# A change to a kernel

A Trainium2 kernel in Tile for eight cores. Each change is traced through the code before it is run; then its result is given, and at the end why.

## The inputs

From the reference program:

~~~python
D_MODEL = 1024
BATCH = 1
SEQ = 256
DEPTH = 2
POOL_WINDOWS = (2, 4, 8, 16)
N_POOL_GROUPS = 4
POOL_GROUP_DIM = 64
POOL_WIDTH = N_POOL_GROUPS * POOL_GROUP_DIM
DIFF_HEADS = 6
DIFF_HEAD_DIM = 64
DIFF_V_DIM = 2 * DIFF_HEAD_DIM
DIFF_QK = 2 * DIFF_HEADS * DIFF_HEAD_DIM
DIFF_WIDTH = DIFF_HEADS * DIFF_V_DIM
DIFF_QBLOCK = 128
CONV_CH = 256
CONV_WIDTH = 31
MOBA_HEADS = 6
MOBA_HEAD_DIM = 128
MOBA_WIDTH = MOBA_HEADS * MOBA_HEAD_DIM
MOBA_BLOCK = 256
MOBA_TOPK = 3
MOBA_QCHUNK = 16
MIX_WIDTH = POOL_WIDTH + DIFF_WIDTH
AB_IN = POOL_WIDTH + 2 * DIFF_QK + DIFF_WIDTH
CD_IN = 2 * CONV_CH + 3 * MOBA_WIDTH
D_FF = -(-8 * D_MODEL // (3 * 256)) * 256
N_AB = (DEPTH + 1) // 2
N_CD = DEPTH // 2
EPS = 1e-6
NEG = -1e30
kernel_name = "hybrid_pool_diffattn_conformer_moba_trunk"
_drawn_inputs = setup_float32
def setup_float32(seed: int = 0) -> dict:
    key = jax.random.key(0)
    ks = jax.random.split(key, 20)
    f32 = jnp.float32
    def nrm(k, shape, s):
        return jax.random.normal(k, shape, f32) * s
    return {
        "x": nrm(ks[0], (BATCH, SEQ, D_MODEL), 1.0),
        "norm_mix_g": 1.0 + nrm(ks[1], (DEPTH, D_MODEL), 0.02),
        "norm_ffn_g": 1.0 + nrm(ks[2], (DEPTH, D_MODEL), 0.02),
        "norm_final_g": 1.0 + nrm(ks[3], (D_MODEL,), 0.02),
        "ab_w_in": nrm(ks[4], (N_AB, D_MODEL, AB_IN), D_MODEL ** -0.5),
        "ab_w_out": nrm(ks[5], (N_AB, MIX_WIDTH, D_MODEL), MIX_WIDTH ** -0.5),
        "pool_w": nrm(ks[6], (N_AB, N_POOL_GROUPS, POOL_GROUP_DIM, POOL_GROUP_DIM), POOL_GROUP_DIM ** -0.5),
        "pool_scale": 1.0 + nrm(ks[7], (N_AB, POOL_WIDTH), 0.02),
        "diff_lambda": nrm(ks[8], (N_AB, 4, DIFF_HEAD_DIM), 0.1),
        "diff_subln_g": 1.0 + nrm(ks[9], (N_AB, DIFF_V_DIM), 0.02),
        "cd_w_in": nrm(ks[10], (N_CD, D_MODEL, CD_IN), D_MODEL ** -0.5),
        "cd_w_out": nrm(ks[11], (N_CD, MIX_WIDTH, D_MODEL), MIX_WIDTH ** -0.5),
        "conv_w": nrm(ks[12], (N_CD, CONV_WIDTH, CONV_CH), CONV_WIDTH ** -0.5),
        "conv_b": nrm(ks[13], (N_CD, CONV_CH), 0.02),
        "conv_ln_g": 1.0 + nrm(ks[14], (N_CD, CONV_CH), 0.02),
        "conv_ln_b": nrm(ks[15], (N_CD, CONV_CH), 0.02),
        "ffn_w_gate": nrm(ks[16], (DEPTH, D_MODEL, D_FF), D_MODEL ** -0.5),
        "ffn_w_up": nrm(ks[17], (DEPTH, D_MODEL, D_FF), D_MODEL ** -0.5),
        "ffn_w_down": nrm(ks[18], (DEPTH, D_FF, D_MODEL), D_FF ** -0.5),
    }
def setup_float32(seed=0):
    import zlib
    import numpy as np
    out = dict(_drawn_inputs(seed))
    spreads = {}
    factors = {'norm_ffn_g': 3.253,
     'norm_final_g': 3.013,
     'pool_scale': 7.182,
     'diff_subln_g': 3.933,
     'conv_b': 5.781,
     'conv_ln_g': 8.0,
     'conv_ln_b': 8.0}
    for name, (base, spread) in spreads.items():
        noise = np.random.default_rng([zlib.crc32(name.encode()), seed]).standard_normal(out[name].shape)
        drawn = base * np.exp(spread * noise) if base else spread * noise
        out[name] = __import__('jax').numpy.asarray(drawn.astype(out[name].dtype))
    for name, factor in factors.items():
        out[name] = (out[name] * factor).astype(out[name].dtype)
    return out
def setup_inputs():
    return {k: jnp.asarray(v).astype(jnp.bfloat16) for k, v in setup_float32(0).items()}
~~~

## The kernel

This version passes the check below. Parts that the changes do not touch are left out, as marked.

~~~python
import numpy as np
import ml_dtypes
import concourse.bass as bass
from concourse import mybir
AF = mybir.ActivationFunctionType
ALU = mybir.AluOpType
AX = mybir.AxisListType
BF = mybir.dt.bfloat16
F32 = mybir.dt.float32
ALL = ("core_a", "core_b", "hbm")
EPS = 1e-6
WINDOWS = (2, 4, 8, 16)
def input_shard_spec():
    return {
        "ab_w_out": (None, None, ALL),
        "cd_w_out": (None, None, ALL),
    }
def _bf(a):
    return np.ascontiguousarray(a.astype(ml_dtypes.bfloat16))
def _consts():
    i = np.arange(128)
    ident = np.eye(128, dtype=np.float32)
    mask = np.where(i[None, :] <= i[:, None], 0.0, -1e30).astype(np.float32)
    c1 = _bf(np.concatenate([ident, mask], axis=1))
    bands = []
    s, t = i[:, None], i[None, :]
    for w in WINDOWS:
        inside = ((t - s) >= 0) & ((t - s) < w)
        first = np.where(inside, 1.0 / np.minimum(t + 1, w), 0.0) - ident
        own = np.where(inside, 1.0 / w, 0.0) - ident
        prev = np.where((t + 128 - s) < w, 1.0 / w, 0.0)
        bands += [first, own, prev]
    cband = _bf(np.concatenate(bands, axis=1))
    p, m = np.arange(128)[:, None], np.arange(64)[None, :]
    tok = (p % 16) == (m // 4)
    sel = [tok & (m % 4 == c) for c in range(4)] + [tok & (p // 16 == 2 * (m % 4) + e) for e in (0, 1)]
    j = np.arange(64)
    same = (j[:, None] // 4 == j[None, :] // 4).astype(np.float32)
    spread = (np.arange(4)[:, None] == (j[None, :] % 4)).astype(np.float32)
    return dict(c1=c1, cband=cband, sel=_bf(np.concatenate(sel, axis=1).astype(np.float32)),
                same=np.ascontiguousarray(same), spread=_bf(spread))
LAND = 1.5
START = (3.5, 4.3)
LOADED = {"win0": (6.5, 9.0), "lam_r": (8.4, 0.0), "vr2": (9.0, 9.5), "bands": (0.0, 9.3), "pw": (0.0, 9.4), "xc": (9.5, 9.8)}
YIELD, AHEAD = 1.2, 40
AT = {"y0": (16.1, 20.9), "h0": (19.0, 24.9), "h0s": (19.1, 25.2), "r0": (28.6, 37.8),
      "n0": (31.3, 40.6), "n0s": (31.4, 41.0), "y1": (42.8, 56.1), "h1": (45.3, 58.6),
      "h1s": (45.8, 59.1), "r1": (54.5, 67.8)}
def kernel(tc, ins, outs):
    nc = tc.nc
    groups = [list(range(8))]
    pid = nc.partition_id()
    cst = {k: nc.inline_tensor(v, name="cst_" + k) for k, v in _consts().items()}
    x = ins["x"][0]
    out = outs[0][0]
    from contextlib import ExitStack
    with ExitStack() as es:
        pool = es.enter_context(tc.sbuf_pool(name="sbuf", bufs=1))
        psum = es.enter_context(tc.psum_pool(name="psum", bufs=1))
        names = ["y0", "h0", "r0", "n0", "y1", "h1"]
        land = {(n, X): pool.tile([128, 8, 128], BF, name=f"l_{n}_{X}") for n in names for X in (0, 1)}
        for X in (0, 1):
            land["o", X] = pool.tile([64, 8, 256], BF, name=f"l_o_{X}")
            land["e", X] = pool.tile([128, 128], BF, name=f"l_e_{X}")
            land["r1", X] = pool.tile([128, 1024], BF, name=f"l_r1_{X}")
            for n in ("h0", "n0", "h1"):
                land[n + "s", X] = pool.tile([128, 8, 1], F32, name=f"l_{n}s_{X}")
        land["first", 0] = pool.tile([128, 8, 1], F32, name="l_first")
        xt = [pool.tile([128, 1024], BF, name=f"x{X}") for X in (0, 1)]
        c1 = pool.tile([128, 256], BF, name="c1")
        vr = pool.tile([8, 128], BF, name="vr")
        nc.sync.dma_start(out=xt[0][:], in_=x[0:128, :])
        nc.scalar.dma_start(out=vr[:], in_=ins["norm_mix_g"][0].rearrange("(k p) -> k p", p=128))
        nc.scalar.dma_start(out=c1[:], in_=cst["c1"][:, :])
        nc.sync.dma_start(out=xt[1][:], in_=x[128:256, :])
        keys = list(land)
        with tc.collective(replica_groups=groups, shared_outs=[land[k][:] for k in keys], sems=len(keys)) as cc:
            sem = dict(zip(keys, cc.sems))
            order = {mybir.EngineType.PE, mybir.EngineType.Activation, mybir.EngineType.DVE, mybir.EngineType.Pool,
                     mybir.EngineType.SP}
            def prog(role):
                with tc.manual_schedule(engines=order):
                    _role(nc, cc, sem, land, pool, psum, ins, cst, xt, c1, vr, x, out, pid, role)
            with tc.If(pid >= 2) as a0:
                prog(2)
            with a0.Else():
                with tc.If(pid == 0) as a1:
                    prog(0)
                with a1.Else():
                    prog(1)
class _A:
    def __init__(self, ap, key):
        self.ap, self.key = ap, key
        self.dtype = ap.dtype
    @property
    def shape(self):
        return self.ap.shape
    def __getitem__(self, i):
        return _A(self.ap[i], self.key)
    def __getattr__(self, name):
        call = getattr(self.ap, name)
        return lambda *args, **kw: _A(call(*args, **kw), self.key)
def _raw(v):
    return v.ap if isinstance(v, _A) else v
class _Op:
    __slots__ = ("id", "eng", "dur", "reads", "writes", "emit", "est", "land", "mark")
class _Stream:
    def __init__(self, gen):
        self.gen, self.pend = gen, []
class _Sched:
    def __init__(self):
        self.free, self.wrote, self.read, self.sent = {}, {}, {}, {}
        self.cur, self.n = None, 0
        self.hop, self.again = {}, {}
        self.marks, self.recent, self.gates = [], [], 0
        self.touch = {}
        self.pe = self.fill = None
        self.share = 0.0
    def add(self, eng, dur, writes, reads, emit, land=None, mark=None):
        op = _Op()
        op.id, op.eng, op.dur, op.emit, op.land = self.n, eng, dur, emit, land
        self.n += 1
        op.mark = mark
        op.writes, op.reads = set(writes), set(reads) - set(writes)
        if self.cur is None:
            self.place(op)
        else:
            self.cur.pend.append(op)
            for k in op.writes | op.reads:
                self.touch.setdefault(k, []).append(op)
    def lag(self, a, b):
        if b == "send":
            return 0.0
        return self.again.get(a, 0.0) if a == b else self.hop.get(a, 0.0)
    def ready(self, op, wrote, read):
        t = 0.0
        for k in op.reads | op.writes:
            w = wrote.get(k)
            if w is not None and (w[1] != op.eng or k in op.reads):
                t = max(t, w[0] + self.lag(w[1], op.eng))
        for k in op.writes:
            for e, r in read.get(k, {}).items():
                if e != op.eng:
                    t = max(t, r + self.lag(e, op.eng))
        return t
    def note(self, op, end, wrote, read):
        for k in op.writes:
            wrote[k] = (end, op.eng)
            read[k] = {}
        for k in op.reads:
            read[k] = dict(read.get(k, {}))
            read[k][op.eng] = max(read[k].get(op.eng, 0.0), end)
    def landing(self, op, end):
        if op.land is None:
            return end
        return max(end + LAND, AT.get(op.land[0], (0, 0))[op.land[1]])
# ... lines 157 to 175 left out
    def blocked(self, op):
        for k in op.reads | op.writes:
            for o in self.touch[k]:
                if o.id >= op.id:
                    break
                if k in o.writes or k in op.writes:
                    return True
        return False
    @staticmethod
    def burst(ops, gap):
        end = ops[0].est
        for op in ops:
            if op.est > end + gap:
                break
            end = op.est + op.dur
        return end
    def fits(self, t, mine, first):
        end = self.burst(mine, 0.02)
        late = end - first[0].est
        return late <= YIELD * max(self.burst(first, end - t) - t, 0.0)
    def due(self, op, t, heads):
        if any(o.eng != "dma" for k in op.writes for o in self.touch[k]):
            return True
        return not any(t - 0.2 < o.est < t + op.dur for h in heads for o in h.get("send", ()))
    def run(self, gens, loader):
        streams = [_Stream(g) for g in gens] + [_Stream(None)]
        self.cur = streams[-1]
        for _ in loader:
            pass
        while True:
            for st in streams:
                while st.gen is not None and len(st.pend) < AHEAD:
                    self.cur, n = st, len(st.pend)
                    if next(st.gen, self) is self:
                        st.gen = None
                    if len(st.pend) == n:
                        break
                self.cur = None
            if not any(st.pend for st in streams):
                if all(st.gen is None for st in streams):
                    return
                continue
            wrote, read = dict(self.wrote), dict(self.read)
            heads, cands = [None] * len(streams), []
            for i, st in sorted(enumerate(streams), key=lambda s: s[1].gen is not None or s[0] < len(gens)):
                free, head = {}, {}
                for op in st.pend:
                    t = max(self.ready(op, wrote, read), free.get(op.eng, self.free.get(op.eng, 0.0)))
                    if op.eng == "send":
                        t = self.ready(op, wrote, read)
                    op.est = t
                    free[op.eng] = t + op.dur
                    self.note(op, t + op.dur + 1.5 if op.eng == "dma" else self.landing(op, t + op.dur), wrote, read)
                    if op.eng not in head:
                        head[op.eng] = []
                        if not self.blocked(op):
                            cands.append((t, i, op))
                    head[op.eng].append(op)
                heads[i] = head
            now = min((t for t, _, op in cands if op.eng != "dma"), default=0.0)
            for i, (t, j, op) in enumerate(cands):
                if op.eng == "dma":
                    op.est = max(t, now)
                    cands[i] = (op.est, j, op)
            cands.sort(key=lambda c: (c[0], c[2].eng != "dma", c[1]))
            pick = None
            for t, i, op in cands:
                if op.eng == "send" or (self.due(op, t, heads) if op.eng == "dma" else all(self.fits(t, heads[i][op.eng], h[op.eng]) for h in heads[:i] if op.eng in h)):
                    pick = (i, op)
                    break
            i, op = pick or cands[0][1:]
            streams[i].pend.remove(op)
            for k in op.reads | op.writes:
                self.touch[k].remove(op)
            self.place(op)
def _size(v):
    n = 1
    for d in v.shape[1:]:
        n *= d
    return n
class _Timed:
    def __init__(self, sched, eng, kind):
        self.sched, self.eng, self.kind = sched, eng, kind
    def cost(self, name, out, args, kw):
# ... lines 260 to 262 left out
        ins = [v for k, v in (*enumerate(args), *kw.items()) if isinstance(v, _A) and k != "accum_out"]
        big = [v for v in ins if _size(v) > 1]
        if self.kind == "ACT":
            return 0.052 + 0.00083 * n + 0.093 * (len(ins) - 1 + ("accum_out" in kw))
        if self.kind == "Pool":
            return 0.505 if kw.get("op") == ALU.pow else 0.05 + 0.002 * n
        if not ins:
            return 0.01 + 0.00104 * n
        if not big:
            return 0.07 + 0.06 * (len(ins) - (1 if name in ("tensor_scalar", "tensor_copy", "reciprocal") else 2) > 0)
        narrow = all(v.dtype == BF for v in ins[:1] + [out])
        psum = [v for v in big if str(v.key).startswith("bank")]
        per = 0.00104
        if name == "tensor_reduce":
            n = max(_size(v) for v in big)
        elif name in ("tensor_copy", "tensor_scalar"):
            if not any(v.dtype == F32 for v in psum):
                per = 0.00026 if narrow and not psum and name == "tensor_scalar" else 0.00052
        elif name == "tensor_tensor" and narrow and not psum and len(out.shape) == 2:
            per = 0.00052
        return 0.066 + per * n + 0.06 * (len(ins) - len(big))
    def __getattr__(self, name):
        call = getattr(self.eng, name)
        def timed(out, *args, **kw):
            dur = self.cost(name, out, args, kw)
            vals = [*args, *kw.values()]
            writes = [v.key for v in (out, kw.get("accum_out")) if v is not None]
            reads = [v.key for v in vals if isinstance(v, _A)]
            mark = None
            if not str(out.key).startswith("bank") and len(out.shape) == 2 and out.shape[1] >= 8:
                mark = out[0:1, 0:8]
            self.sched.add(self.eng, dur, writes, reads,
                           lambda: call(_raw(out), *map(_raw, args), **{k: _raw(v) for k, v in kw.items()}), mark=mark)
        return timed
def _role(nc, cc, sem, land, pool, psum, ins, cst, xt, c1, vr, x, out, pid, role):
    attn = role == 2
    ck = _Sched()
    PE = _Timed(ck, nc.tensor, "PE")
    ck.hop = {nc.tensor: 0.197, nc.vector: 0.16, nc.scalar: 0.16, nc.gpsimd: 0.07}
    ck.again = {nc.vector: 0.06}
    mm, T = PE.matmul, PE.transpose
    ck.pe = nc.tensor
    ck.free[nc.tensor] = 1.6 if attn else 8.7
    ck.free["dma"] = 13.0 if attn else 10.0
    act = _Timed(ck, nc.scalar, "ACT").activation
    V = _Timed(ck, nc.vector, "DVE")
    G = _Timed(ck, nc.gpsimd, "Pool")
    nc.scalar.preload_act_table_set("exp_and_others")
    def sb(shape, dtype, name):
        if name in LOADED:
            ck.wrote[name] = (LOADED[name][0 if attn else 1], None)
        return _A(pool.tile(shape, dtype, name=name), name)
    banks = [[_A(psum.tile([128, 512], F32, name=f"bank{X}{i}"), f"bank{X}{i}") for i in range((4, 3)[X])] for X in (0, 1)]
    turn = [0, 0]
    def acc(X):
        turn[X] = (turn[X] + 1) % (len(banks[X]) - 1)
        return banks[X][turn[X] + 1]
    def tr(X):
        return acc(X)[:].bitcast(BF)
    def st(X):
        return banks[X][0]
    xt = [_A(t, f"x{X}") for X, t in enumerate(xt)]
    for X in (0, 1):
        ck.wrote[f"x{X}"] = (START[X], None)
    c1, vr = _A(c1, "c1"), _A(vr, "vr")
    land = {k: _A(t, k) for k, t in land.items()}
    idle = psum.tile([128, 512], F32, name="idle")
    ident, mask = c1[:, 0:128], c1[:, 128:256]
    def own(src):
        return src[:, bass.ds(pid * 128, 128)] if attn else src[:, role * 128:(role + 1) * 128]
    def ld(dst, src):
        if isinstance(dst, _A) and ck.cur is None:
            nc.sync.dma_start(out=dst.ap, in_=src)
            return
        load = isinstance(dst, _A)
        def emit():
            if load and ck.marks:
                m = ck.marks[-1]
                ck.marks.clear()
                ck.gates += 1
                nc.sync.dma_start(out=pool.tile([1, 8], m.dtype, name=f"gate{ck.gates}")[:], in_=m.ap)
            nc.sync.dma_start(out=_raw(dst), in_=_raw(src))
        ck.add("dma", _size(dst) * 256 / 2e5 + 0.1 if load else 0.2, [dst.key] if load else [], [] if load else [src.key], emit)
    def rows(src, k0, k1):
        return src[k0 * 128:k1 * 128, :].rearrange("(k p) f -> p k f", p=128)
    w0, w1 = ins["ab_w_in"][0], ins["cd_w_in"][0]
    NW0 = 384 if attn else 128
    NW1 = 384 if attn else 512
    win = [sb([128, 8, NW0], BF, "win0"), sb([128, 8, NW1], BF, "win1")]
    def load_win(l, k0, k1, js=(0, 1, 2)):
        w = (w0, w1)[l]
        if not attn:
            ld(win[l][:, k0:k1, :], rows(w[:, role * 128:(role + 1) * 128] if l == 0 else w[:, 0:512], k0, k1))
            return
        base = (256, 512)[l]
        for j in js:
            ld(win[l][:, k0:k1, j * 128:(j + 1) * 128], rows(w[:, bass.ds(pid * 128 + (base + j * 768 - 256), 128)], k0, k1))
    wo = [sb([128, 8, 128], BF, f"wo{l}") for l in (0, 1)]
    NF = 384 if attn else 256
    if attn:
        first_unit = nc.s_assert_within(pid * 384 - 256, 512, 2432, skip_runtime_bounds_check_because="on cores 2 to 7 only")
    def hidden(j, n):
        return bass.ds(first_unit + j, n) if attn else slice(role * 256 + j, role * 256 + j + n)
    wg = [sb([128, 8, NF], BF, f"wg{l}") for l in (0, 1)]
    wu = [sb([128, 8, NF], BF, f"wu{l}") for l in (0, 1)]
    wd = [sb([128, NF // 128, 1024], BF, f"wd{l}") for l in (0, 1)]
    def load_wo(l):
        for k in (0, 4):
            ld(wo[l][:, k:k + 4, :], rows(ins[("ab_w_out", "cd_w_out")[l]][0], k, k + 4))
    def load_gu(t, name, l, k, n):
        ld(t[l][:, k:k + n, :], rows(ins[name][l][:, hidden(0, NF)], k, k + n))
    NV = 4 if attn else 74
    if attn:
        load_win(0, 0, 4, (0, 1))
        load_win(0, 4, 8, (0, 1))
        load_win(0, 0, 8, (2,))
    else:
        load_win(0, 0, 4)
        load_win(0, 4, 8)
    vr2 = sb([NV, 128], BF, "vr2")
    if attn:
        lam_r = sb([128, 256], BF, "lam_r")
        ld(lam_r[:], ins["diff_lambda"][0].flatten().partition_broadcast(128))
    else:
        bands = sb([128, 2, 3, 128], BF, "bands")
        ld(bands[:], cst["cband"][:, role * 768:(role + 1) * 768].rearrange("p (g k t) -> p g k t", g=2, k=3))
        pw = sb([128, 128], BF, "pw")
        G.memset(pw[:], 0.0)
        for g in (0, 1):
            ld(pw[g * 64:(g + 1) * 64, g * 64:(g + 1) * 64], ins["pool_w"][0, 2 * role + g])
        for r0, n in ((4, "pool_scale"), (6, "conv_b"), (8, "conv_ln_g"), (10, "conv_ln_b")):
            ld(vr2[r0:r0 + 2, :], ins[n][:, :].rearrange("a (k p) -> (a k) p", p=128))
        ld(vr2[12:74, :], ins["conv_w"][0].rearrange("a (k p) -> (a k) p", p=128))
    ld(vr2[0:1, :], own(ins["norm_ffn_g"][0:1, :]))
    ld(vr2[1:2, :], own(ins["norm_mix_g"][1:2, :]))
    ld(vr2[2:3, :], own(ins["norm_ffn_g"][1:2, :]))
    ld(vr2[3:4, :], ins["diff_subln_g"][:, :])
    xc = sb([128, 2, 128], BF, "xc")
    ld(xc[:], (x[:, bass.ds(pid * 128, 128)] if attn else x[:, role * 128:(role + 1) * 128]).rearrange("(k p) f -> p k f", p=128))
    load_wo(0)
    for k in (0, 4):
        load_gu(wg, "ffn_w_gate", 0, k, 4)
    sel = sb([128, 6, 64], BF, "sel")
    same = sb([64, 64], F32, "same")
    spread = sb([4, 64], BF, "spread")
    g4 = sb([4, 256], BF, "g4")
    ld(spread[:], cst["spread"][:, :])
    ld(g4[:], ins["norm_final_g"][:].rearrange("(c f) -> c f", f=256))
    def loader():
        for l in (0, 1):
            if l == 1:
                for k in range(0, 8, 4):
                    for j in range(3) if attn else (0,):
                        load_win(1, k, k + 4, (j,))
                        yield
                load_wo(1)
                yield
                for k in range(0, 8, 2):
                    load_gu(wg, "ffn_w_gate", 1, k, 2)
                    yield
            for k in range(0, 8, 2):
                load_gu(wu, "ffn_w_up", l, k, 2)
                yield
            for j in range(NF // 128):
                ld(wd[l][:, j, :], ins["ffn_w_down"][l][hidden(j * 128, 128), :])
                yield
        ld(same[:], cst["same"][:, :])
        ld(sel[:], cst["sel"][:, :].rearrange("p (c m) -> p c m", c=6))
        yield
    ones = sb([128, 128], BF, "ones")
# ... lines 433 to 438 left out
    vec = sb([128, 8], F32, "vec")
    vec2 = sb([128, NV], F32, "vec2")
    gf = sb([64, 256], F32, "gf")
    h = [sb([128, 128], F32, f"h{X}") for X in (0, 1)]
    if attn:
        qz = [sb([128, 2, 128], BF, f"qz{X}") for X in (0, 1)]
        for X in (0, 1):
            V.memset(qz[X][:], 0.0)
        gsub = sb([128, 1], F32, "gsub")
        nlam = sb([128, 1], F32, "nlam")
    else:
        diag = [sb([128, 36, 128], BF, "diag0"), sb([128, 26, 128], BF, "diag1")]
        wh = sb([128, 62], BF, "wh")
        centre = sb([128, 3, 128], BF, "centre")
        lnh = sb([128, 4], F32, "lnh")
        V.memset(centre[:], -1.0 / 256)
    def send(key, src, **pat):
        dst = land[key][:].ap
        def emit():
            inc = cc.remote_dma_broadcast_einops(dst, src.ap, remote_sem=sem[key], **pat)
            cc.wait_inc(sem[key], inc, acquire=[dst])
        ck.add("send", 0.0, [land[key].key], [src.key], emit, land=key)
    def gather(n, X, src):
        send((n, X), src, repeat="R p f -> S p R f")
    ck.fill = lambda: nc.tensor.matmul(idle[:], ones.ap[:], frow.ap[:], start=True, stop=True)
    def fill():
        ck.add(nc.tensor, 0.25, [], ["ones", "frow"], ck.fill)
    gather("first", 0, mhalf[:, 0:1])
    def powh(m, tag):
        yield
        r = sb([128, 1], F32, tag)
        G.tensor_tensor(r[:], m, mhalf[:], op=ALU.pow)
        yield
        return r
    def setup():
        if attn:
            for _ in range(5):
                fill()
        vp = tr(0)
        T(vp[:, 0:8], vr[:], ident[0:8, 0:8])
        V.tensor_copy(vec[:], vp[:, 0:8])
        V.tensor_copy(identf[:], ident)
        yield
        if attn:
            lp = sb([128, 2, 64], F32, "lp")
            lr = lam_r[:].rearrange("p (a b c) -> p a b c", a=2, b=2)
            V.tensor_tensor(lp[:], lr[:, :, 0, :], lr[:, :, 1, :], op=ALU.mult)
            ls = sb([128, 2], F32, "ls")
            V.tensor_reduce(ls[:], lp[:], axis=AX.X, op=ALU.add)
            le = sb([128, 2], F32, "le")
            act(le[:], ls[:], AF.Exp)
            V.scalar_tensor_tensor(nlam[:], le[:, 1:2], -0.2, le[:, 0:1], op0=ALU.add, op1=ALU.subtract)
    def setup2(X):
        vp = tr(X)
        T(vp[:, 0:NV], vr2[:], ident[0:NV, 0:NV])
        V.tensor_copy(vec2[:], vp[:, 0:NV])
        yield
        for i in (0, 1):
            xcp = tr(X)
            T(xcp[:, 0:128], xc[:, i, :], ident)
            act(h[i][:], xcp[:, 0:128], AF.Copy)
        if attn:
            V.tensor_scalar(gsub[:], vec2[:, 3:4], 0.8, None, op0=ALU.mult)
            return
        V.tensor_scalar(wh[:], vec2[:, 12:74], 0.5, None, op0=ALU.mult)
        V.tensor_scalar(centre[:, 1, :], ident, -1.0 / 256, None, op0=ALU.add)
        V.tensor_scalar(lnh[:], vec2[:, 8:12], 0.5, None, op0=ALU.mult)
    ready = []
    def diags():
        while not ready:
            yield
        def some(eng, j, n):
            d, o = (diag[0], 0) if j < 36 else (diag[1], 36)
            eng.tensor_tensor(d[:, j - o:j - o + n, :], ident.unsqueeze(1).to_broadcast([128, n, 128]),
                              wh[:, j:j + n].unsqueeze(2).to_broadcast([128, n, 128]), op=ALU.mult)
        for i in range(13):
            some(G, 36 + 2 * i, 2)
            if i < 12:
                some(V, 3 * i, 3)
            yield
    def gains():
        gp = acc(1)
        mm(gp[0:64, 0:256], spread[:], g4[:], start=True, stop=True)
        act(gf[:], gp[0:64, 0:256], AF.Copy)
        yield
    kT, vS, qTs = {}, {}, [None, None]
    xT, uS = [None, None], [None, None]
    first = ((64, 0), (0, 64))
    def publish(n, X, p, col, last=False):
        hg = sb([128, 128], BF, f"hg_{n}{X}")
        V.tensor_scalar(hg[:], p, vec2[:, col:col + 1], None, op0=ALU.mult)
        gather(n, X, hg[:])
        yield
        sq = sb([128, 128], BF, f"sq_{n}{X}")
        act(sq[:], p, AF.Square)
        yield
        ss = acc(X)
        mm(ss[:, 0:1], sq[:], ones[:, 0:1], start=True, stop=True)
        yield
        s1 = sb([128, 1], F32, f"ss_{n}{X}")
        V.tensor_copy(s1[:], ss[:, 0:1])
        gather(n + "s", X, s1[:])
        yield
        if last:
            hb = sb([128, 128], BF, f"hb{X}")
            act(hb[:], p, AF.Copy)
            yield
            t = tr(X)
            T(t[:, 0:128], hb[:], ident)
            yield
            hT = h[X] = sb([128, 128], BF, f"hT{X}")
            act(hT[:], t[:, 0:128], AF.Copy)
            send(("e", X), hT[:], rearrange="R (S t) f -> S (R t) f")
        else:
            V.tensor_copy(h[X][:], p)
    def half_rstd(n, X):
        j = sb([128, 8], F32, f"rj_{n}{X}")
        m = sb([128, 1], F32, f"rm_{n}{X}")
        V.tensor_scalar(j[:], land[n + "s", X][:].rearrange("p r b -> p (r b)"), 4.0 / 1024, 4.0 * EPS,
                        op0=ALU.mult, op1=ALU.add, accum_out=m[:])
        return (yield from powh(m[:], f"rr_{n}{X}"))
    def l0_pre(X):
# ... lines 561 to 577 left out
        return (yield from powh(m[:], f"xr{X}"))
    def qkv(X, src, l, rstd, qscale, kscale):
        w = win[l]
        p, pv = acc(X), acc(X)
# ... lines 582 to 614 left out
    def probs(X, subs, res):
# ... lines 616 to 630 left out
        for u in reversed(range(subs)):
            P = sb([128, nk], BF, f"P{subs}{u}{X}")
# ... lines 633 to 636 left out
    def transposed(a, X, tag):
        n = X + 1
        t = tr(X)
        for j in range(n):
            T(t[:, j * 128:(j + 1) * 128], a[:, j * 128:(j + 1) * 128], ident)
        yield
        o = sb([128, n, 128], BF, tag)
        V.tensor_copy(o[:].rearrange("p a b -> p (a b)"), t[:, 0:n * 128])
        yield
        return o
    def l0_attn(X):
# ... lines 648 to 687 left out
        yT = sb([128, 128], BF, f"yT0{X}")
        V.tensor_scalar(yT[:], t[:, 0:128], gsub[:], None, op0=ALU.mult)
        gather("y0", X, yT[:])
    def l0_pool(X):
        r = yield from l0_pre(X)
        if X == 0:
            yield from setup2(X)
            ready.append(True)
        p = acc(X)
        for k in range(8):
            mm(p[:, 0:128], xT[X][:, k, :], win[0][:, k, :], start=(k == 0), stop=(k == 7))
        yield
        u = uS[X] = sb([128, 128], BF, f"u{X}")
        V.tensor_scalar(u[:], p[:, 0:128], r[:], None, op0=ALU.mult)
        yield
        while uS[0] is None:
            yield
        dT = st(X)
        for g in (0, 1):
            cols = slice(g * 64, (g + 1) * 64)
            if X == 0:
                mm(dT[cols, 0:128], uS[0][:, cols], bands[:, g, 0, :], start=True, stop=True)
            else:
                mm(dT[cols, 0:128], uS[0][:, cols], bands[:, g, 2, :], start=True, stop=False)
                mm(dT[cols, 0:128], uS[1][:, cols], bands[:, g, 1, :], start=False, stop=True)
        yield
        d = sb([128, 128], BF, f"dT{X}")
        V.tensor_copy(d[:], dT[:, 0:128])
        yield
        yp = acc(X)
        mm(yp[:, 0:128], pw[:], d[:], start=True, stop=True)
        yield
        yT = sb([128, 128], BF, f"yT0{X}")
        V.tensor_scalar(yT[:], yp[:, 0:128], vec2[:, 4 + role:5 + role], None, op0=ALU.mult)
        gather("y0", X, yT[:])
        ck.share = 0.6
    def out_proj(X, l):
        p = st(X)
        mm(p[:, 0:128], identf[:], h[X][:], start=True, stop=False)
        Y = land[f"y{l}", X]
        for k in range(8):
            if l == 1 and X == 0 and k < 2:
                for i in (0, 1):
                    o = first[i][0]
                    mm(p[:, o:o + 64], wo[l][:, k, :], Y[:, i, k * 64:(k + 1) * 64], start=False, stop=False)
                continue
            if l == 1 and k < 2:
                rhs = Y[:, 0:2, k * 64:(k + 1) * 64]
                o = p[:, 0:128].rearrange("p (a b) -> p a b", a=2)
            else:
                rhs, o = Y[:, k, :], p[:, 0:128]
            mm(o, wo[l][:, k, :], rhs, start=False, stop=(k == 7))
        yield
        yield from publish(f"h{l}", X, p[:, 0:128], 0 if l == 0 else 2, last=(l == 1))
    def ffn(X, l):
        n = f"h{l}"
        H = land[n, X]
        g, u = acc(X), acc(X)
        for k in range(8):
            mm(g[:, 0:NF], H[:, k, :], wg[l][:, k, :], start=(k == 0), stop=(k == 7))
            if k % 4 == 3:
                yield
# ... lines 750 to 752 left out
        for k in range(8):
            mm(u[:, 0:NF], H[:, k, :], wu[l][:, k, :], start=(k == 0), stop=(k == 7))
            if k % 4 == 3:
                yield
        yield
        th = sb([128, NF], BF, f"th{l}{X}")
        act(th[:], g[:, 0:NF], AF.Tanh, scale=rh[:])
        yield
        us = sb([128, NF], BF, f"us{l}{X}")
        act(us[:], u[:, 0:NF], AF.Copy, scale=r2[:])
        yield
        w = sb([128, NF], BF, f"fw{l}{X}")
# ... lines 765 to 784 left out
        for half in (0, 1):
# ... lines 786 to 797 left out
            if half == 0:
                act(pf[:, 0:512], ps[0][:], AF.Copy)
                yield
        act(pf[:, 512:1024], ps[1][:], AF.Copy)
        if l == 0:
            send(("r0", X), part[:], rearrange="R p S f -> S p R f")
        else:
            send(("r1", X), pf, rearrange="R (S t) f -> S (R t) f")
    def reduce0(X):
        p = st(X)
        mm(p[:, 0:128], identf[:], h[X][:], start=True, stop=False)
        R = land["r0", X]
        for k in range(8):
            mm(p[:, 0:128], ident, R[:, k, :], start=False, stop=(k == 7))
        yield
        yield from publish("n0", X, p[:, 0:128], 1)
    def l1_attn(X):
        yield from qkv(X, land["n0", X], 1, half_rstd("n0", X), 128 ** -0.5, 2.0)
        res = []
        yield from probs(X, 1, res)
        ((P, sm),) = res
        ri = sb([128, 1], F32, f"ri1{X}")
        V.reciprocal(ri[:], sm[:])
        a = sb([128, 128 * (X + 1)], BF, f"a1{X}")
        V.tensor_scalar(a[:], P[:], ri[:], None, op0=ALU.mult)
        yield
        aT = yield from transposed(a, X, f"aT1{X}")
        o = st(X)
        for kt in range(X + 1):
            mm(o[:, 0:128], vS[1, kt][:], aT[:, kt, :], start=(kt == 0), stop=(kt == X))
        yield
        yT = sb([128, 128], BF, f"yT1{X}")
        V.tensor_copy(yT[:], o[:, 0:128])
        gather("y1", X, yT[:])
    cv = []
    def l1_conv(X):
        t0 = X * 128 + first[role][X]
        lo = t0 if (role, X) == (0, 1) else max(t0 - 30, 0)
        n = t0 + 64 - lo
        H = land["n0", X]
        ls = slice(lo - X * 128, lo - X * 128 + n)
        w = win[1]
        m = 64 if n == 64 else 128
        bp, up = acc(X), acc(X)
        for p, c in ((bp, 256), (up, 0)):
            for k in range(8):
                mm(p[0:m, 0:256], H[:, k, 0:m], w[:, k, c:c + 256], start=(k == 0), stop=(k == 7))
            yield
        r = yield from half_rstd("n0", X)
        th = sb([128, 256], BF, f"cth{X}")
        act(th[0:m, :], bp[0:m, 0:256], AF.Tanh, scale=r[0:m, :])
        yield
        ur = sb([128, 256], F32, f"cur{X}")
        V.tensor_scalar(ur[0:m, :], up[0:m, 0:256], r[0:m, :], 2.0, op0=ALU.mult, op1=ALU.mult)
        yield
        gl = sb([128, 256], BF, f"cgl{X}")
        V.scalar_tensor_tensor(gl[0:m, :], th[0:m, :], 1.0, ur[0:m, :], op0=ALU.add, op1=ALU.mult)
        yield
        gt = tr(X)
        for c in (0, 1):
            T(gt[:, c * m:(c + 1) * m], gl[0:m, c * 128:(c + 1) * 128], ident[0:m, 0:m])
        yield
        if role == 0:
            while X == 1 and not cv:
                yield
            if X == 0:
                cv.append(sb([128, 2, 158], BF, "chg"))
            hg, at, base = cv[0], lo - 34, t0 - 30 - 34
        else:
            hg, at, base = sb([128, 2, 94], BF, f"chg{X}"), 94 - n, 0
            if X == 0:
                V.memset(hg[:, :, 0:30], 0.0)
        V.tensor_copy(hg[:, :, at:at + n], gt[:, 0:2 * m].rearrange("p (c t) -> p c t", c=2)[:, :, m - n:m])
        yield
        cp = [acc(X), acc(X)]
        for c in (0, 1):
            for j in range(31):
                i = 2 * j + c
                mm(cp[c][:, 0:64], diag[i >= 36][:, i - 36 * (i >= 36), :], hg[:, c, base + j:base + j + 64], start=(j == 0), stop=(j == 30))
        yield
        cb = sb([128, 2, 64], BF, f"cb{X}")
        act(cb[:, 0, :], cp[0][:, 0:64], AF.Identity, bias=vec2[:, 6:7])
        yield
        V.tensor_scalar(cb[:, 1, :], cp[1][:, 0:64], vec2[:, 7:8], None, op0=ALU.add)
        yield
        dp = acc(X)
        for c in (0, 1):
            mm(dp[0:64, 0:256], cb[:, c, :], centre[:, 1 - c:3 - c, :].rearrange("p a b -> p (a b)"), start=(c == 0), stop=(c == 1))
        yield
        dq = sb([64, 256], BF, f"cdq{X}")
        va = sb([64, 1], F32, f"cva{X}")
        act(dq[:], dp[0:64, 0:256], AF.Square, accum_out=va[:])
        dS = sb([64, 256], F32, f"cdS{X}")
        act(dS[:], dp[0:64, 0:256], AF.Copy)
        yield
        vm = sb([64, 1], F32, f"cvm{X}")
        V.tensor_scalar(vm[:], va[:], 1.0 / 256, EPS, op0=ALU.mult, op1=ALU.add)
        yield
        rs = sb([64, 1], F32, f"crs{X}")
        G.tensor_tensor(rs[:], vm[:], mhalf[0:64, :], op=ALU.pow)
        yield
        ds = sb([64, 64], F32, f"cds{X}")
        V.tensor_scalar(ds[:], identf[0:64, 0:64], rs[:], None, op0=ALU.mult)
        yield
        zp = [st(X), acc(X)]
        for c in (0, 1):
            mm(zp[c][:, 0:64], dS[:, c * 128:(c + 1) * 128], ds[:], start=True, stop=True)
        yield
        tz = sb([128, 2, 64], F32, f"ctz{X}")
# ... lines 907 to 909 left out
        for c in (1, 0):
            V.tensor_scalar(zh[:, c, :], zp[c][:, 0:64], lnh[:, c:c + 1], lnh[:, 2 + c:3 + c], op0=ALU.mult, op1=ALU.add)
        yield
        yT = sb([128, 128], BF, f"yT1{X}")
        fl = lambda t: t[:].rearrange("p a b -> p (a b)")
        V.scalar_tensor_tensor(yT[:], fl(tz), 1.0, fl(zh), op0=ALU.add, op1=ALU.mult)
        gather("y1", X, yT[:])
    def final(X):
        R = land["r1", X]
        p = st(X)
        for c in range(4):
            mm(p[0:64, 0:256], sel[:, c, :], R[:, c * 256:(c + 1) * 256], start=(c == 0), stop=False)
        for e in (0, 1):
            mm(p[0:64, e * 128:(e + 1) * 128], sel[:, 4 + e, :], land["e", X][:], start=False, stop=(e == 1))
        yield
        sq = sb([64, 256], F32, f"zsq{X}")
        ss = sb([64, 1], F32, f"zss{X}")
        act(sq[:], p[0:64, 0:256], AF.Square, accum_out=ss[:])
        yield
        tot = acc(X)
        mm(tot[0:64, 0:1], same[:], ss[:], start=True, stop=True)
        yield
        m = sb([64, 1], F32, f"zm{X}")
        V.tensor_scalar(m[:], tot[0:64, 0:1], 1.0 / 1024, EPS, op0=ALU.mult, op1=ALU.add)
        yield
        r = sb([64, 1], F32, f"zr{X}")
        G.tensor_tensor(r[:], m[:], mhalf[0:64, :], op=ALU.pow)
        yield
        o = sb([64, 256], BF, f"o{X}")
        V.scalar_tensor_tensor(o[:], p[0:64, 0:256], r[:], gf[:], op0=ALU.mult, op1=ALU.mult)
        gather("o", X, o[:])
        if role == 0:
            ld(out[X * 128:(X + 1) * 128, :].flatten().rearrange("(R p f) -> p R f", R=8, p=64), land["o", X][:])
    def stream(X):
        yield from (l0_attn if attn else l0_pool)(X)
        yield from out_proj(X, 0)
        if X == 1:
            yield from gains()
        yield from ffn(X, 0)
        yield from reduce0(X)
        yield from (l1_attn if attn else l1_conv)(X)
        yield from out_proj(X, 1)
        yield from ffn(X, 1)
        yield from final(X)
    ck.run([setup(), stream(0), stream(1)] + ([] if attn else [diags()]), loader())
    import sys as _s; print("SENT", role, {f"{a}{b}": round(t+9,1) for (a,b),t in ck.sent.items()}, file=_s.stderr, flush=True)
~~~

## The check

Each version is built for the chip and then run in the instruction-level simulator with its race detector on. The run must end, and the outputs must be finite and agree with the reference within bounds. A version can fail by a data race, a semaphore race, a deadlock, NaN or inf, wrong values, a read of memory that it has not written, or a refusal by the build. The simulator fills memory that was never written with NaN and refuses most reads of bytes that still belong to an earlier tile. Tile gives a tile its slot at its first write; tiles of one tag take their slots in the order in which the code first writes them, while other ready work may be reordered; a deadlock over slots is found when the kernel is built.

## Change 1, to the kernel above

~~~diff
--- before.py
+++ after.py
@@ -34,18 +34,23 @@
     p, m = np.arange(128)[:, None], np.arange(64)[None, :]
     tok = (p % 16) == (m // 4)
     sel = [tok & (m % 4 == c) for c in range(4)] + [tok & (p // 16 == 2 * (m % 4) + e) for e in (0, 1)]
+    pick = np.zeros((2, 2, 128, 94), np.float32)
+    for j in range(94):
+        for r in (0, 1):
+            t = r * 64 + j - 30
+            pick[r, int(t < 0), t % 128, j] = 1.0
     j = np.arange(64)
     same = (j[:, None] // 4 == j[None, :] // 4).astype(np.float32)
     spread = (np.arange(4)[:, None] == (j[None, :] % 4)).astype(np.float32)
     return dict(c1=c1, cband=cband, sel=_bf(np.concatenate(sel, axis=1).astype(np.float32)),
-                same=np.ascontiguousarray(same), spread=_bf(spread))
+                pick=_bf(pick.transpose(2, 0, 1, 3).reshape(128, 376)), same=np.ascontiguousarray(same), spread=_bf(spread))
 LAND = 1.5
 START = (3.5, 4.3)
 LOADED = {"win0": (6.5, 9.0), "lam_r": (8.4, 0.0), "vr2": (9.0, 9.5), "bands": (0.0, 9.3), "pw": (0.0, 9.4), "xc": (9.5, 9.8)}
 YIELD, AHEAD = 1.2, 40
 AT = {"y0": (16.1, 20.9), "h0": (19.0, 24.9), "h0s": (19.1, 25.2), "r0": (28.6, 37.8),
-      "n0": (31.3, 40.6), "n0s": (31.4, 41.0), "y1": (42.8, 56.1), "h1": (45.3, 58.6),
-      "h1s": (45.8, 59.1), "r1": (54.5, 67.8)}
+      "n0": (31.3, 40.7), "n0s": (31.4, 41.0), "y1": (42.8, 56.2), "h1": (45.4, 58.7),
+      "h1s": (45.9, 59.1), "r1": (54.6, 67.9)}
 def kernel(tc, ins, outs):
     nc = tc.nc
     groups = [list(range(8))]
@@ -78,16 +83,13 @@
             sem = dict(zip(keys, cc.sems))
             order = {mybir.EngineType.PE, mybir.EngineType.Activation, mybir.EngineType.DVE, mybir.EngineType.Pool,
                      mybir.EngineType.SP}
-            def prog(role):
+            def prog(attn):
                 with tc.manual_schedule(engines=order):
-                    _role(nc, cc, sem, land, pool, psum, ins, cst, xt, c1, vr, x, out, pid, role)
-            with tc.If(pid >= 2) as a0:
-                prog(2)
-            with a0.Else():
-                with tc.If(pid == 0) as a1:
-                    prog(0)
-                with a1.Else():
-                    prog(1)
+                    _role(nc, cc, sem, land, pool, psum, ins, cst, xt, c1, vr, x, out, pid, attn)
+            with tc.If(pid >= 2) as arm:
+                prog(True)
+            with arm.Else():
+                prog(False)
 class _A:
     def __init__(self, ap, key):
         self.ap, self.key = ap, key
@@ -294,8 +296,9 @@
             self.sched.add(self.eng, dur, writes, reads,
                            lambda: call(_raw(out), *map(_raw, args), **{k: _raw(v) for k, v in kw.items()}), mark=mark)
         return timed
-def _role(nc, cc, sem, land, pool, psum, ins, cst, xt, c1, vr, x, out, pid, role):
-    attn = role == 2
+def _role(nc, cc, sem, land, pool, psum, ins, cst, xt, c1, vr, x, out, pid, attn):
+    if not attn:
+        pid = nc.s_assert_within(pid, 0, 1, skip_runtime_bounds_check_because="on cores 0 and 1 only")
     ck = _Sched()
     PE = _Timed(ck, nc.tensor, "PE")
     ck.hop = {nc.tensor: 0.197, nc.vector: 0.16, nc.scalar: 0.16, nc.gpsimd: 0.07}
@@ -329,7 +332,7 @@
     idle = psum.tile([128, 512], F32, name="idle")
     ident, mask = c1[:, 0:128], c1[:, 128:256]
     def own(src):
-        return src[:, bass.ds(pid * 128, 128)] if attn else src[:, role * 128:(role + 1) * 128]
+        return src[:, bass.ds(pid * 128, 128)]
     def ld(dst, src):
         if isinstance(dst, _A) and ck.cur is None:
             nc.sync.dma_start(out=dst.ap, in_=src)
@@ -352,7 +355,7 @@
     def load_win(l, k0, k1, js=(0, 1, 2)):
         w = (w0, w1)[l]
         if not attn:
-            ld(win[l][:, k0:k1, :], rows(w[:, role * 128:(role + 1) * 128] if l == 0 else w[:, 0:512], k0, k1))
+            ld(win[l][:, k0:k1, :], rows(own(w) if l == 0 else w[:, 0:512], k0, k1))
             return
         base = (256, 512)[l]
         for j in js:
@@ -361,8 +364,10 @@
     NF = 384 if attn else 256
     if attn:
         first_unit = nc.s_assert_within(pid * 384 - 256, 512, 2432, skip_runtime_bounds_check_because="on cores 2 to 7 only")
+    else:
+        first_unit = pid * 256
     def hidden(j, n):
-        return bass.ds(first_unit + j, n) if attn else slice(role * 256 + j, role * 256 + j + n)
+        return bass.ds(first_unit + j, n)
     wg = [sb([128, 8, NF], BF, f"wg{l}") for l in (0, 1)]
     wu = [sb([128, 8, NF], BF, f"wu{l}") for l in (0, 1)]
     wd = [sb([128, NF // 128, 1024], BF, f"wd{l}") for l in (0, 1)]
@@ -385,20 +390,21 @@
         ld(lam_r[:], ins["diff_lambda"][0].flatten().partition_broadcast(128))
     else:
         bands = sb([128, 2, 3, 128], BF, "bands")
-        ld(bands[:], cst["cband"][:, role * 768:(role + 1) * 768].rearrange("p (g k t) -> p g k t", g=2, k=3))
+        ld(bands[:], cst["cband"][:, bass.ds(pid * 768, 768)].rearrange("p (g k t) -> p g k t", g=2, k=3))
         pw = sb([128, 128], BF, "pw")
         G.memset(pw[:], 0.0)
         for g in (0, 1):
-            ld(pw[g * 64:(g + 1) * 64, g * 64:(g + 1) * 64], ins["pool_w"][0, 2 * role + g])
-        for r0, n in ((4, "pool_scale"), (6, "conv_b"), (8, "conv_ln_g"), (10, "conv_ln_b")):
+            ld(pw[g * 64:(g + 1) * 64, g * 64:(g + 1) * 64], ins["pool_w"][0][bass.ds(pid * 2 + g, 1)].rearrange("a b c -> (a b) c"))
+        for r0, n in ((6, "conv_b"), (8, "conv_ln_g"), (10, "conv_ln_b")):
             ld(vr2[r0:r0 + 2, :], ins[n][:, :].rearrange("a (k p) -> (a k) p", p=128))
+        ld(vr2[4:5, :], own(ins["pool_scale"]))
         ld(vr2[12:74, :], ins["conv_w"][0].rearrange("a (k p) -> (a k) p", p=128))
     ld(vr2[0:1, :], own(ins["norm_ffn_g"][0:1, :]))
     ld(vr2[1:2, :], own(ins["norm_mix_g"][1:2, :]))
     ld(vr2[2:3, :], own(ins["norm_ffn_g"][1:2, :]))
     ld(vr2[3:4, :], ins["diff_subln_g"][:, :])
     xc = sb([128, 2, 128], BF, "xc")
-    ld(xc[:], (x[:, bass.ds(pid * 128, 128)] if attn else x[:, role * 128:(role + 1) * 128]).rearrange("(k p) f -> p k f", p=128))
+    ld(xc[:], own(x).rearrange("(k p) f -> p k f", p=128))
     load_wo(0)
     for k in (0, 4):
         load_gu(wg, "ffn_w_gate", 0, k, 4)
@@ -447,6 +453,8 @@
         gsub = sb([128, 1], F32, "gsub")
         nlam = sb([128, 1], F32, "nlam")
     else:
+        pick = sb([128, 2, 94], BF, "pick")
+        ld(pick[:], cst["pick"][:, bass.ds(pid * 188, 188)].rearrange("p (a b) -> p a b", a=2))
         diag = [sb([128, 36, 128], BF, "diag0"), sb([128, 26, 128], BF, "diag1")]
         wh = sb([128, 62], BF, "wh")
         centre = sb([128, 3, 128], BF, "centre")
@@ -523,7 +531,6 @@
         yield
     kT, vS, qTs = {}, {}, [None, None]
     xT, uS = [None, None], [None, None]
-    first = ((64, 0), (0, 64))
     def publish(n, X, p, col, last=False):
         hg = sb([128, 128], BF, f"hg_{n}{X}")
         V.tensor_scalar(hg[:], p, vec2[:, col:col + 1], None, op0=ALU.mult)
@@ -718,7 +725,7 @@
         mm(yp[:, 0:128], pw[:], d[:], start=True, stop=True)
         yield
         yT = sb([128, 128], BF, f"yT0{X}")
-        V.tensor_scalar(yT[:], yp[:, 0:128], vec2[:, 4 + role:5 + role], None, op0=ALU.mult)
+        V.tensor_scalar(yT[:], yp[:, 0:128], vec2[:, 4:5], None, op0=ALU.mult)
         gather("y0", X, yT[:])
         ck.share = 0.6
     def out_proj(X, l):
@@ -726,11 +733,6 @@
         mm(p[:, 0:128], identf[:], h[X][:], start=True, stop=False)
         Y = land[f"y{l}", X]
         for k in range(8):
-            if l == 1 and X == 0 and k < 2:
-                for i in (0, 1):
-                    o = first[i][0]
-                    mm(p[:, o:o + 64], wo[l][:, k, :], Y[:, i, k * 64:(k + 1) * 64], start=False, stop=False)
-                continue
             if l == 1 and k < 2:
                 rhs = Y[:, 0:2, k * 64:(k + 1) * 64]
                 o = p[:, 0:128].rearrange("p (a b) -> p a b", a=2)
@@ -829,51 +831,41 @@
         yT = sb([128, 128], BF, f"yT1{X}")
         V.tensor_copy(yT[:], o[:, 0:128])
         gather("y1", X, yT[:])
-    cv = []
+    glu = []
     def l1_conv(X):
-        t0 = X * 128 + first[role][X]
-        lo = t0 if (role, X) == (0, 1) else max(t0 - 30, 0)
-        n = t0 + 64 - lo
         H = land["n0", X]
-        ls = slice(lo - X * 128, lo - X * 128 + n)
         w = win[1]
-        m = 64 if n == 64 else 128
         bp, up = acc(X), acc(X)
         for p, c in ((bp, 256), (up, 0)):
             for k in range(8):
-                mm(p[0:m, 0:256], H[:, k, 0:m], w[:, k, c:c + 256], start=(k == 0), stop=(k == 7))
+                mm(p[:, 0:256], H[:, k, :], w[:, k, c:c + 256], start=(k == 0), stop=(k == 7))
             yield
         r = yield from half_rstd("n0", X)
         th = sb([128, 256], BF, f"cth{X}")
-        act(th[0:m, :], bp[0:m, 0:256], AF.Tanh, scale=r[0:m, :])
+        act(th[:], bp[:, 0:256], AF.Tanh, scale=r[:])
         yield
         ur = sb([128, 256], F32, f"cur{X}")
-        V.tensor_scalar(ur[0:m, :], up[0:m, 0:256], r[0:m, :], 2.0, op0=ALU.mult, op1=ALU.mult)
+        V.tensor_scalar(ur[:], up[:, 0:256], r[:], 2.0, op0=ALU.mult, op1=ALU.mult)
         yield
         gl = sb([128, 256], BF, f"cgl{X}")
-        V.scalar_tensor_tensor(gl[0:m, :], th[0:m, :], 1.0, ur[0:m, :], op0=ALU.add, op1=ALU.mult)
-        yield
-        gt = tr(X)
+        V.scalar_tensor_tensor(gl[:], th[:], 1.0, ur[:], op0=ALU.add, op1=ALU.mult)
+        yield
+        while len(glu) < X:
+            yield
+        glu.append(gl)
+        gt = acc(X)
         for c in (0, 1):
-            T(gt[:, c * m:(c + 1) * m], gl[0:m, c * 128:(c + 1) * 128], ident[0:m, 0:m])
-        yield
-        if role == 0:
-            while X == 1 and not cv:
-                yield
-            if X == 0:
-                cv.append(sb([128, 2, 158], BF, "chg"))
-            hg, at, base = cv[0], lo - 34, t0 - 30 - 34
-        else:
-            hg, at, base = sb([128, 2, 94], BF, f"chg{X}"), 94 - n, 0
-            if X == 0:
-                V.memset(hg[:, :, 0:30], 0.0)
-        V.tensor_copy(hg[:, :, at:at + n], gt[:, 0:2 * m].rearrange("p (c t) -> p c t", c=2)[:, :, m - n:m])
+            for i in range(X, -1, -1):
+                mm(gt[:, c * 94:(c + 1) * 94], glu[i][:, c * 128:(c + 1) * 128], pick[:, X - i, :], start=(i == X), stop=(i == 0))
+        yield
+        hg = sb([128, 2, 94], BF, f"chg{X}")
+        V.tensor_copy(hg[:].rearrange("p a b -> p (a b)"), gt[:, 0:188])
         yield
         cp = [acc(X), acc(X)]
         for c in (0, 1):
             for j in range(31):
                 i = 2 * j + c
-                mm(cp[c][:, 0:64], diag[i >= 36][:, i - 36 * (i >= 36), :], hg[:, c, base + j:base + j + 64], start=(j == 0), stop=(j == 30))
+                mm(cp[c][:, 0:64], diag[i >= 36][:, i - 36 * (i >= 36), :], hg[:, c, j:j + 64], start=(j == 0), stop=(j == 30))
         yield
         cb = sb([128, 2, 64], BF, f"cb{X}")
         act(cb[:, 0, :], cp[0][:, 0:64], AF.Identity, bias=vec2[:, 6:7])
@@ -938,7 +930,7 @@
         o = sb([64, 256], BF, f"o{X}")
         V.scalar_tensor_tensor(o[:], p[0:64, 0:256], r[:], gf[:], op0=ALU.mult, op1=ALU.mult)
         gather("o", X, o[:])
-        if role == 0:
+        if not attn:
             ld(out[X * 128:(X + 1) * 128, :].flatten().rearrange("(R p f) -> p R f", R=8, p=64), land["o", X][:])
     def stream(X):
         yield from (l0_attn if attn else l0_pool)(X)
@@ -952,4 +944,4 @@
         yield from ffn(X, 1)
         yield from final(X)
     ck.run([setup(), stream(0), stream(1)] + ([] if attn else [diags()]), loader())
-    import sys as _s; print("SENT", role, {f"{a}{b}": round(t+9,1) for (a,b),t in ck.sent.items()}, file=_s.stderr, flush=True)
+    import sys as _s; print("SENT", 2 if attn else 0, {f"{a}{b}": round(t+9,1) for (a,b),t in ck.sent.items()}, file=_s.stderr, flush=True)
~~~

### Trace

1. Hunks in order.
 - `_consts` gains `pick`, stored as [128, 376] bf16. `AT` changes a few estimates.
 - `kernel`: three role arms become two.
 - `_role`: `pid` is asserted to be in 0..1 on the pool cores. `own`, `load_win`, `hidden`, `bands`, `pool_w` and `xc` use dynamic slices.
 - `vr2`: the loop loses `(4, "pool_scale")`, and one `ld(vr2[4:5, :], ...)` is added.
 - New SBUF tile `pick` [128, 2, 94]. `first` is removed.
 - `yT` scale reads `vec2[:, 4:5]`. `out_proj` loses its swapped-half case.
 - `l1_conv` uses all 128 tokens and replaces transposes with selection matmuls into `gt`.
 - The output store runs on cores 0 and 1.

2. Are the dynamic slices in bounds? With pid 0 or 1: `bands` covers 0..767 or 768..1535 of 12·128 = 1536. `pick` covers 0..187 or 188..375 of 376. `hidden` starts at 0 or 256 with 256 columns. `own` gives 0..127 or 128..255. `pool_w` uses `pid * 2 + g`, that is 0,1 or 2,3 of 4, and `[1, 64, 64]` flattens to [64, 64]. All but those of `pick`, which is new, match the old constants.

3. Does `pick` hold the right rows? `t = r * 64 + j - 30`. Core 0, j=0: t=-30, plane 1, row 98. j=30: t=0, plane 0, row 0. j=93: t=63, row 63. Core 1: j=0 gives t=34 and j=93 gives 127, all in plane 0. The transpose(2, 0, 1, 3) puts r outermost in the columns, 188 per r, and `a=2` then splits the planes. Correct.

4. Does the selection sum use the right planes? For X=0 the loop has i=0 only: `pick[:, 0, :]`, start and stop both true; columns with t<0 are all zero, the causal padding. For X=1, i=1 uses plane 0 with start, then i=0 uses plane 1 with stop. Operands are bf16, K=128 tokens, M=128 channels, N=94; `gt` columns 0..93 and 94..187 lie in one 2 KiB bank (752 bytes). The c=1 start clears the bank's bits after group c=0 has ended. The Trainium skill's PSUM page says only bits are cleared, not data, so c=0 stays readable.

5. Can `glu` be empty when read? `while len(glu) < X: yield` holds X=1 until X=0 has appended. Stream 0 does not wait on stream 1 here, so there is no cycle. The append order gives `glu[0]` as tile 0.

6. Is a PSUM bank reused too early? For X=1 there are two rotating banks, b1 and b2. `bp` and `up` take both, `gt` takes the first back after `th` has read `bp`, and `cp` takes the next two. The old `tr(X)` also consumed one `acc`, so the turn is unchanged. `gt` is copied to `hg` before the second `cp` write in program order, and Tile orders the accesses by the tiles.

7. Does the token layout still match in `out_proj`? Both conv cores now own half `pid` of each 128 tokens, for X=0 as well. `Y[:, 0:2, k*64:...]` maps source i to output columns i·64..i·64+63. For k=0 and 1 these are channel halves c, and `yT` is laid out `p (a b)` with 64 tokens per c. It agrees without the swap.

8. Conv windows: `hg[:, c, j:j + 64]`, j=0..30, last slice 30..93 of 94. Output token 0 with j=30 reads column 30, its own token; j=0 reads 30 tokens back. Correct. The old `V.memset(hg[:, :, 0:30], 0.0)` is covered by zero columns of `pick`.

9. Does the second output store race? Each of cores 0 and 1 receives `land["o", X]` by the same gather and stores to its own `out`; the same values are written. The printed code gives no sign that `out` is one memory shared by cores, so nothing is held against this.

10. Who writes every row of `vr2` on pool cores? NV = 74. Rows 0, 1, 2, 3: the four `ld` lines. Row 4: `ld(vr2[4:5, :], own(ins["pool_scale"]))`. Rows 6-7, 8-9, 10-11: the loop. Rows 12..73: `conv_w`. Row 5 formerly came from the two-row `pool_scale` load; now no printed line writes it. The omitted lines after `ones` follow these loads and are unchanged; no printed line there names `vr2`.

11. Is row 5 read? `T(vp[:, 0:NV], vr2[:], ident[0:NV, 0:NV])` takes all 74 partitions, row 5 among them. `vr2` has bufs 1 and its own name; the attention arm's `vr2` covers only 4 rows and never runs on these cores. So the row holds the simulator's NaN fill.

12. Does the NaN spread? `V.tensor_copy(vec2[:], vp[:, 0:NV])` copies at least column 5 as NaN. The skill's TensorE page describes a transpose as `out = in.T @ identity`. Under that formula each output element sums over all 74 rows, and NaN·0 is NaN, so all of `vec2` turns NaN, including columns 0..2 (`publish`), column 4 (`yT`), 6..7 and the derived `wh` and `lnh`. Then `hg` and `y0` carry NaN to every core. If the transpose only moves data, NaN sits in column 5 alone, and no printed line uses it: columns 0..2, 3:4 (attention), 4:5, 6:8, 8:12, 12:74 are read. In that case NaN still appears in `vp` and `vec2` on the way.

13. Remaining checks: `pick` adds 376 bytes per partition while `chg` shrinks, so space moves little. The `V.tensor_copy` of `hg` reads PSUM fp32 and writes SBUF bf16, a legal pair. `pick` is loaded once before the schedule runs and Tile adds its wait.

14. Weighing: indices, banks and the wait on `glu` hold. The one fault is row 5 of `vr2`, unwritten yet transposed early in `l0_pool` through `setup2`, on every schedule. It should first show as NaN in `vec2`, spreading from there if the transpose multiplies. What leaves doubt is a transpose that moves data exactly with the lone NaN column unnoticed. The forecast is NaN.

Verdict before the run: it produces NaN or inf (chance of passing: 27 in 100).

### Result

The version produced NaN or inf.

~~~text
concourse.bass_interp.WorkerFailure: Worker process crashed during simulation: 1 (exit code 1), 2 (exit code 1)
Worker 1 raised bass_rust.NonfiniteError: bank02_1030 has 128 nan elements, 1.3513513513513513%
(The other workers' errors are in this exception's `raised`, and on stderr.)
~~~

## Trying a fix

Steps 10 and 11 found it: `bank02` fits `vp = tr(0)` in `setup2`, and 128 NaN at 1.35 % is one column of 128 × 74, row 5 of `vr2`. It is step 12's data-moving case. A repair can write row 5 before the transpose.

~~~diff
--- before.py
+++ after.py
@@ -398,5 +398,6 @@
         for r0, n in ((6, "conv_b"), (8, "conv_ln_g"), (10, "conv_ln_b")):
             ld(vr2[r0:r0 + 2, :], ins[n][:, :].rearrange("a (k p) -> (a k) p", p=128))
-        ld(vr2[4:5, :], own(ins["pool_scale"]))
+        for r0 in (4, 5):
+            ld(vr2[r0:r0 + 1, :], own(ins["pool_scale"]))
         ld(vr2[12:74, :], ins["conv_w"][0].rearrange("a (k p) -> (a k) p", p=128))
     ld(vr2[0:1, :], own(ins["norm_ffn_g"][0:1, :]))
~~~

Rows 0 to 73 of `vr2` are then all written, so the transpose reads finite numbers. Row 5 repeats row 4 and column 5 of `vec2` has no printed reader. The load adds one small DMA on disjoint bytes and no space. What remains is a fault that the early NaN hid, in the new convolution path or in the output stores of cores 0 and 1; the indices recounted there hold, so passing is likely. Chance of passing: 84 in 100.

The patched version passed the check.

The patched version passed in the simulator and was not run on a chip, so row 5 was the only fault the check could find. The patch leaves every value the printed code uses as it was: row 5 gets a second copy of this core's `pool_scale` slice, which only quiets the check. That no left-out line reads column 5 of `vec2` is assumed, since those lines are not printed. It gives up one small extra DMA and no part of the change. The passing run covers the new convolution path and both output stores without testing either alone.

## Why change 1 failed

The rule that decides the case comes from the check's text: memory that was never written holds NaN, and a version fails by NaN, here one in an intermediate PSUM tile. The transpose over NV rows reads a row whether or not its value is used later. Before the change the two-row load of `pool_scale` filled rows 4 and 5 together, which protected the row that neither core's slice now covers.

The count shows that the simulator's transpose kept the stale row in its own column, and on the pool cores printed lines read columns 0:3, 4:5, 6:8, 8:12 and 12:74. Whether silicon's transpose would keep a stale NaN to its column is not run.

The trace in hindsight. The forecast of NaN was right, and steps 10 and 11 decided it. Step 12 left open whether all of `vec2` or only one column turns NaN. The count settles that for the simulator: one column. So step 14's "spreading from there if the transpose multiplies" does not occur.

Step 14 is false in "It should first show as NaN in `vec2`": the error names a PSUM tile, which is written before the copy to `vec2`. Step 12's "copies at least column 5 as NaN" and "NaN still appears in `vp` and `vec2`" are borne out only for `vp`: the run stopped on the PSUM tile, and no NaN in `vec2` is shown.

The failing run does not test steps 2 to 9; the patched version passes with those lines unchanged, which speaks for them. Step 10 rested in part on left-out lines, since it took the lines omitted after `ones` not to write `vr2`; the one NaN column bears that out for row 5.

To carry over. When a load into part of a tile is narrowed, list the writer of every row against the widest later read of that tile, here a transpose over all NV rows, even if the freed row's result is never used.
